# A change to a kernel

A Trainium2 kernel in Tile. Each change is traced through the code before it is run; then its result is given, and at the end why.

## The inputs

From the reference program:

~~~python
D_MODEL = 1024
BATCH = 1
SEQ = 1024
DEPTH = 1
DEC_BATCH = 1
DEC_SEQ = 512
PAST_LEN = 128
HEAD_DIM = 64
DIL_PAIRS = ((128, 1), (512, 4), (2048, 16))
HEADS_PER_DIL = 4
N_ATTN_HEADS = HEADS_PER_DIL * len(DIL_PAIRS)
ATTN_WIDTH = N_ATTN_HEADS * HEAD_DIM
N_GMLP_GROUPS = 4
GMLP_GROUP_DIM = 64
GMLP_WIDTH = N_GMLP_GROUPS * GMLP_GROUP_DIM
GMLP_CHUNK = 128
MIX_WIDTH = ATTN_WIDTH + GMLP_WIDTH
IN_WIDTH = 3 * ATTN_WIDTH + 2 * GMLP_WIDTH
D_FF = ((-(-8 * D_MODEL // 3) + 255) // 256) * 256
N_MOD = 6
RMS_EPS = 1e-6
LN_EPS = 1e-5
NEG_INF = -1e30
kernel_name = "hybrid_dilated_attn_gmlp_encoder"
_drawn_inputs = setup_inputs
def setup_inputs(seed: int = 0) -> dict:
    key = jax.random.key(seed)
    ks = jax.random.split(key, 18)
    f32 = jnp.float32
    nrm = lambda k, shape, s: jax.random.normal(k, shape, f32) * s
    gain = lambda k, shape: 1.0 + 0.02 * jax.random.normal(k, shape, f32)
    return {
        "x_prompt": jax.random.normal(ks[0], (BATCH, SEQ, D_MODEL), f32),
        "x_sample": jax.random.normal(ks[1], (DEC_BATCH, DEC_SEQ, D_MODEL), f32),
        "c_prompt": jax.random.normal(ks[2], (BATCH, D_MODEL), f32),
        "c_sample": jax.random.normal(ks[3], (DEC_BATCH, D_MODEL), f32),
        "w_ada": nrm(ks[4], (DEPTH, D_MODEL, N_MOD * D_MODEL), 0.5 * D_MODEL ** -0.5),
        "b_ada": nrm(ks[5], (DEPTH, N_MOD * D_MODEL), 0.02),
        "g_pre_mix": gain(ks[6], (DEPTH, D_MODEL)),
        "w_in": nrm(ks[7], (DEPTH, D_MODEL, IN_WIDTH), D_MODEL ** -0.5),
        "w_s": nrm(ks[8], (DEPTH, N_GMLP_GROUPS, GMLP_CHUNK, GMLP_CHUNK), GMLP_CHUNK ** -0.5),
        "b_s": gain(ks[9], (DEPTH, N_GMLP_GROUPS, GMLP_CHUNK)),
        "g_gmlp": gain(ks[10], (DEPTH, GMLP_WIDTH)),
        "w_out": nrm(ks[11], (DEPTH, MIX_WIDTH, D_MODEL), MIX_WIDTH ** -0.5),
        "g_post_mix": gain(ks[12], (DEPTH, D_MODEL)),
        "g_pre_ffn": gain(ks[13], (DEPTH, D_MODEL)),
        "w_gu": nrm(ks[14], (DEPTH, D_MODEL, 2 * D_FF), D_MODEL ** -0.5),
        "w_down": nrm(ks[15], (DEPTH, D_FF, D_MODEL), D_FF ** -0.5),
        "g_post_ffn": gain(ks[16], (DEPTH, D_MODEL)),
    }
def setup_inputs(seed=0):
    import zlib
    import numpy as np
    out = dict(_drawn_inputs(seed))
    spreads = {}
    factors = {'g_pre_mix': 6.865,
     'b_s': 30.847,
     'g_gmlp': 28.344,
     'g_post_mix': 8.0,
     'g_pre_ffn': 19.714,
     'g_post_ffn': 33.803}
    for name, (base, spread) in spreads.items():
        noise = np.random.default_rng([zlib.crc32(name.encode()), seed]).standard_normal(out[name].shape)
        drawn = base * np.exp(spread * noise) if base else spread * noise
        out[name] = __import__('jax').numpy.asarray(drawn.astype(out[name].dtype))
    for name, factor in factors.items():
        out[name] = (out[name] * factor).astype(out[name].dtype)
    return out
~~~

## The kernel

This version passes the check below.

~~~python
import math
from contextlib import ExitStack
import numpy as np
import concourse.bass as bass
import concourse.tile as tile
from concourse import bass_isa, mybir
F32 = mybir.dt.float32
F32R = mybir.dt.float32r
I32 = mybir.dt.int32
AF = mybir.ActivationFunctionType
ALU = mybir.AluOpType
AX = mybir.AxisListType
PSUM = bass.MemoryType.PSUM
DRAM = bass.MemoryType.DRAM
RED = bass_isa.ReduceOp
D = 1024
KC = 8
NG = 3
TG = 512
DFF = 2816
NJ = DFF // 128
RMS_EPS = 1e-6
LN_EPS = 1e-5
NEG = -1e30
GELU_C = math.sqrt(2.0 / math.pi)
GELU_A = 0.044715
RSQRT_MAGIC = 0x5F3759DF
def alibi(h):
    return float(np.float32(2.0) ** (np.float32(-8.0) * np.float32(h + 1) / np.float32(12)))
def distance_tables():
    k = np.arange(128)[:, None]
    out = []
    w = np.arange(256)[None, :]
    d = np.abs(w - 64 - k)
    out.append(np.where(d <= 64, -d, NEG))
    for b in (-1, 0, 1):
        n = np.arange(128)[None, :]
        d = np.abs(2 * (n - k) + b)
        out.append(np.where(d <= 64, -4 * d, NEG))
    n = np.arange(128)[None, :]
    d = np.abs(n - k)
    out.append(np.where((n - k) % 2 == 0, -8 * d, NEG))
    out.append(np.where((n - k) % 4 == 0, -4 * d, NEG))
    return np.concatenate([np.asarray(o, np.float32) for o in out], axis=1)
def v3(ap, w):
    return ap.rearrange("p (a b) -> p a b", b=w)
def weave(a, b):
    todo = [a, b]
    while todo:
        g = todo.pop(0)
        try:
            next(g)
        except StopIteration:
            continue
        todo.append(g)
        yield
class Group:
    def __init__(self, halves, st, c):
        self.halves = halves
        self.n = TG * len(halves)
        self.st = st
        self.nt = self.n // 128
        self.c = c
class Layer:
    def __init__(self, tc, ctx, a):
        self.tc = tc
        self.nc = tc.nc
        self.a = a
        self.P = Group([0, 1], 8, 0)
        self.S = Group([2], 4, 1)
        pool = lambda name, **kw: ctx.enter_context(tc.tile_pool(name=name, bufs=1, **kw))
        self.cp = pool("cp")
        self.sb = pool("sb")
        self.ps = pool("ps", space=PSUM)
        self.dr = pool("dr", space=DRAM)
        self.mix = self.dr.tile([NG, KC, 128, TG], F32, name="mix")
        self.x1 = self.dr.tile([NG, 128, KC, TG], F32, name="x1")
        self.h = {}
        self.rs2 = {}
        self.pending = []
        self.wlo = 0
        self.ready = {}
        self.ada_due = -RATE[3]
        self.back = []
        self.ada = iter(())
    BUFS = dict(wraw=4, whl=4, h=16, sc=5, qk=4, v=5, st=3, vm=2, pp=2, ta=3, tb=2, tj=1, xc=2, acc=2, rs=2, rq=4, gs=2)
    def t(self, tag, shape, dt=F32):
        return self.sb.tile(shape, dt, tag=tag, name=tag, bufs=self.BUFS[tag])
    def t4(self, tag, dt=F32):
        return self.t(tag, [128, 1024], dt)
    def t2(self, tag, dt=F32):
        return self.t(tag, [128, 512], dt)
    PBUFS = dict(mm=4, st=2, pv=2)
    def p(self, tag):
        return self.ps.tile([128, 512], F32, tag="p" + tag, name="p" + tag, bufs=self.PBUFS[tag])
    def tick(self, n):
        if n < 0:
            self.flush()
        while n and self.back:
            if next(self.back[0], self) is self:
                self.back.pop(0)
            else:
                n -= 1
    def flush(self):
        todo, self.pending = self.pending, []
        with self.tc.high_priority(offset=EARLY["s"]):
            for f in todo:
                f()
    def split(self, hi, lo, src, eng=None):
        self.nc.scalar.copy(hi, src)
        (eng or self.nc.vector).tensor_tensor(out=lo, in0=src, in1=hi.bitcast(F32), op=ALU.subtract)
    def weights(self, src, n=1024, share=0):
        ws = []
        for o in range(0, n, 512):
            e = min(512, n - o)
            w = self.t("whl", [128, 2, 512], F32R)
            raw = self.t2("wraw")
            self.nc.sync.dma_start(out=raw[:, :e], in_=src[:, o:o + e])
            self.wlo = (self.wlo + share) % 4
            eng = self.nc.gpsimd if self.wlo < share else self.nc.vector
            self.split(w[:, 0, :e], w[:, 1, :e], raw[:, :e], eng)
            ws.append(w)
        return ws
    def mm(self, out, lhsT, rhs, start, stop=True):
        self.nc.tensor.matmul(out, lhsT, rhs, start=start, stop=stop, skip_group_check=True)
    def mm3(self, out, w, kcs, hs, first=True, last=True):
        n = len(kcs)
        for i, (k, hk) in enumerate(zip(kcs, hs)):
            o = slice(128 * (k % 4), 128 * (k % 4) + 128)
            wh, wl = w[k // 4][:, 0, o], w[k // 4][:, 1, o]
            self.mm(out, wh, hk[:, 0], first and i == 0, False)
            self.mm(out, wh, hk[:, 1], False, False)
            self.mm(out, wl, hk[:, 0], False, last and i == n - 1)
    def rsqrt(self, y, v, t, ss, scale, eps):
        nc = self.nc
        nc.vector.tensor_scalar(out=v, in0=ss, scalar1=scale, scalar2=eps, op0=ALU.mult, op1=ALU.add)
        nc.vector.tensor_scalar(out=y.bitcast(I32), in0=v.bitcast(I32), scalar1=1, scalar2=None,
                                op0=ALU.arith_shift_right)
        nc.vector.tensor_scalar(out=y.bitcast(I32), in0=y.bitcast(I32), scalar1=-1, scalar2=RSQRT_MAGIC,
                                op0=ALU.mult, op1=ALU.add)
        for _ in range(3):
            nc.vector.tensor_tensor(out=t, in0=y, in1=y, op=ALU.mult)
            nc.vector.scalar_tensor_tensor(out=t, in0=v, scalar=-0.5, in1=t, op0=ALU.mult, op1=ALU.mult)
            nc.vector.scalar_tensor_tensor(out=y, in0=t, scalar=1.5, in1=y, op0=ALU.add, op1=ALU.mult)
    def square_sum(self, squares):
        nc = self.nc
        acc = self.t2("acc")
        for i, sq in enumerate(squares):
            if i == 0:
                sq(acc)
            else:
                t = self.t2("ta")
                sq(t)
                nc.vector.tensor_tensor(out=acc, in0=acc, in1=t, op=ALU.add)
        return acc
    def rms_slow(self, ss):
        self.nc.gpsimd.partition_all_reduce(ss, ss, channels=128, reduce_op=RED.add)
        y = self.t("rs", [128, 512])
        self.rsqrt(y, self.t2("tb"), self.t2("tb"), ss, 1.0 / D, RMS_EPS)
        return y
    def rms(self, ss, keep=True):
        with self.tc.high_priority(offset=EARLY["r"]):
            return self.rms_now(ss, keep)
    def rms_now(self, ss, keep):
        nc = self.nc
        n = ss.shape[-1] // 128
        ps = self.p("st")
        for i in range(n):
            self.mm(ps[:, 2 * i:2 * i + 2], ss[:, 128 * i:128 * i + 128], self.ones.broadcast_to((128, 2)), i == 0)
        y = self.t("rq", [128, 4])[:, :n]
        nc.vector.tensor_scalar(out=y, in0=ps[:, 0:2 * n:2], scalar1=1.0 / D, scalar2=RMS_EPS, op0=ALU.mult, op1=ALU.add)
        nc.gpsimd.tensor_tensor(out=y, in0=y, in1=self.half8[:, :n], op=ALU.pow)
        return self.spread(y, keep) if keep is not None else y
    def spread(self, y, keep):
        nc = self.nc
        n = y.shape[-1]
        dg = self.t2("tb")
        ps = self.p("st")
        for i in range(n):
            o = slice(128 * i, 128 * i + 128)
            nc.scalar.activation(dg[:, o], self.ident, AF.Copy, scale=y[:, i:i + 1])
            self.mm(ps[:, o], self.ones.broadcast_to((128, 128)), dg[:, o], i == 0)
        if not keep:
            return ps
        rs = self.t("rs", [128, 512])
        nc.scalar.copy(rs, ps)
        return rs
    def load_chunk(self, src, tag="xc"):
        x = self.t2(tag)
        self.nc.sync.dma_start(out=x, in_=src)
        return x
    def constants(self):
        nc, a, cp = self.nc, self.a, self.cp
        self.par = cp.tile([128, 96], F32, name="par")
        nc.sync.dma_start(out=self.par, in_=a["par"])
        self.cst = cp.tile([128, 128 + 896], F32, name="cst")
        nc.scalar.dma_start(out=self.cst[:, 0:128], in_=a["cst"][:, 0:128])
        c = self.cst
        self.ident = c[:, 0:128]
        o = 128
        self.D0, self.D1, self.D2 = c[:, o:o + 256], c[:, o + 256:o + 640], c[:, o + 640:o + 768]
        self.D2s = c[:, o + 768:o + 896]
        p = self.par
        self.gains = [p[:, 8 * i:8 * i + 8] for i in range(4)]
        self.b_ada = p[:, 32:80].rearrange("p (m k) -> p m k", k=8)
        cT = v3(p[:, 80:96], 2)
        self.mod = cp.tile([128, 6, 8, 2], F32, name="mod")
        self.G = [cp.tile([128, 8, 2], F32, name=f"G{i}") for i in range(4)]
        self.part = cp.tile([128, 8, 2], F32, name="part")
        self.sbc = cp.tile([128, 2, 512], F32, name="sbc")
        self.ones = cp.tile([128, 1], F32, name="ones")
        nc.gpsimd.memset(self.ones, 1.0)
        self.half8 = cp.tile([128, 8], F32, name="half8")
        nc.gpsimd.memset(self.half8, -0.5)
        self.sil = cp.tile([128, 8, 2], F32, name="sil")
        th = cp.tile([128, 8, 2], F32, name="th")
        nc.scalar.activation(th, cT, AF.Tanh, scale=0.5)
        nc.vector.scalar_tensor_tensor(out=th, in0=th, scalar=1.0, in1=cT, op0=ALU.add, op1=ALU.mult)
        nc.vector.tensor_scalar(out=self.sil, in0=th, scalar1=0.5, scalar2=None, op0=ALU.mult)
    def gmlp_constants(self):
        wraw = self.t2("xc")
        self.nc.sync.dma_start(out=wraw, in_=self.a["ws"])
        self.wsp = self.t("v", [128, 4, 2, 128], F32R)
        self.split(self.wsp[:, :, 0], self.wsp[:, :, 1], v3(wraw, 128))
        self.row = self.t("vm", [128, 264])
        self.nc.sync.dma_start(out=self.row, in_=self.a["row"])
    def finish_mod(self, m, ks):
        nc = self.nc
        for g in range(2):
            nc.vector.tensor_tensor(out=self.mod[:, m, ks, g], in0=self.mod[:, m, ks, g],
                                    in1=self.b_ada[:, m, ks], op=ALU.add)
            i, gain, one = {1: (0, 0, 1.0), 2: (1, 1, 0.0), 4: (2, 2, 1.0), 5: (3, 3, 0.0)}.get(m, (None,) * 3)
            if i is not None:
                nc.vector.scalar_tensor_tensor(out=self.G[i][:, ks, g], in0=self.mod[:, m, ks, g], scalar=one,
                                               in1=self.gains[gain][:, ks], op0=ALU.add, op1=ALU.mult)
    def ada_first(self):
        nc = self.nc
        z = []
        for i in range(2):
            t = self.t("v", [128, 4, 256])
            nc.vector.memset(t, 0.0)
            nc.vector.tensor_copy(t[:, :, 96:98], self.sil[:, 4 * i:4 * i + 4])
            z.append(t)
        for ch in range(4):
            ps = self.p("st")
            for pc in range(4):
                w = self.t("h", [128, 2, 4, 128])
                nc.sync.dma_start(out=w, in_=self.a["wada1"][ch, pc])
                for k2 in range(2):
                    kc = 2 * pc + k2
                    for q in range(4):
                        self.mm(ps[:, 0:128], z[kc // 4][:, kc % 4, 96 - 32 * q:224 - 32 * q], w[:, k2, q],
                                kc == 0 and q == 0, kc == 7 and q == 3)
            tr = self.t2("pp")
            nc.vector.transpose(out=tr[:, 0:128], in_=ps[:, 0:128])
            ks = slice(2 * ch, 2 * ch + 2)
            nc.vector.tensor_copy(self.mod[:, 0:2, ks, :],
                                  tr[:, 0:128].rearrange("p (m k i) -> p m k i", m=2, k=2)[:, :, :, 0:2])
            self.finish_mod(0, ks)
            self.finish_mod(1, ks)
            yield
    def ada_rest(self, ms):
        nc = self.nc
        for hf in range(2):
            for g in range(2):
                t = self.t2("tj")
                s = self.sbc[:, g]
                nc.sync.dma_start(out=s, in_=self.a["crow"][:, g, 512 * hf:512 * hf + 512])
                nc.scalar.activation(t, s, AF.Tanh, scale=0.5)
                nc.vector.scalar_tensor_tensor(out=s, in0=t, scalar=1.0, in1=s, op0=ALU.add, op1=ALU.mult)
                nc.vector.tensor_scalar(out=s, in0=s, scalar1=0.5, scalar2=None, op0=ALU.mult)
            for m in ms:
                for kc in range(8):
                    w = self.t2("wraw")
                    nc.sync.dma_start(out=w, in_=self.a["wada2"][m - 2, kc, :, 512 * hf:512 * hf + 512])
                    for g in range(2):
                        o = self.part[:, kc, g:g + 1] if hf else self.mod[:, m, kc, g:g + 1]
                        nc.vector.scalar_tensor_tensor(out=w if g else self.t2("tj"), in0=w, scalar=1.0,
                                                       in1=self.sbc[:, g], op0=ALU.mult, op1=ALU.mult, accum_out=o)
                    yield
                if hf:
                    nc.vector.tensor_tensor(out=self.mod[:, m], in0=self.mod[:, m], in1=self.part, op=ALU.add)
                    self.finish_mod(m, slice(0, 8))
    def x_stats(self, load):
        nc = self.nc
        def sq(kc):
            def f(out):
                nc.scalar.activation(out, load(kc), AF.Square)
            return f
        return self.rms(self.square_sum([sq(kc) for kc in range(KC)]))
    def x_stats_behind(self, load, rs, gi):
        nc = self.nc
        acc = self.t2("acc")
        for kc in range(KC):
            x = load(kc)
            if kc == 0:
                nc.scalar.activation(acc, x, AF.Square)
            else:
                nc.scalar.activation(x, x, AF.Square)
                nc.vector.tensor_tensor(out=acc, in0=acc, in1=x, op=ALU.add)
            yield
        rs[gi] = self.rms(acc)
    def alongside(self, g):
        self.back.insert(0, weave(self.back.pop(0), g) if self.back else g)
    def modulate(self, load, rs, G, sh, c, hs, eng=None):
        nc = self.nc
        for kc in range(KC):
            x = load(kc)
            t = self.t2("tb")
            nc.vector.tensor_tensor(out=t, in0=x, in1=rs, op=ALU.mult)
            h = self.t("h", [128, 2, 512], F32R)
            nc.scalar.activation(t, t, AF.Identity, bias=sh[:, kc, c:c + 1], scale=G[:, kc, c:c + 1])
            self.split(h[:, 0], h[:, 1], t, eng)
            hs.append(h)
            yield
    def chunks(self, src):
        return lambda kc: self.load_chunk(src[:, kc])
    def resident(self, src, tags):
        ts = []
        for i, tag in enumerate(tags):
            t = self.t(tag, [128, 2, 512])
            self.nc.sync.dma_start(out=t, in_=src[:, 2 * i:2 * i + 2])
            ts.append(t)
        return lambda kc: ts[kc // 2][:, kc % 2]
    def make_h(self, gi, rs, load, eng=None):
        self.h[gi] = []
        return self.modulate(load, rs, self.G[0], self.mod[:, 0], 0 if gi < 2 else 1, self.h[gi], eng)
    def project(self, grp, tiles, steps, between=None):
        ws = [self.ready.pop(ti, None) or self.weights(self.a["win"][ti], share=SHARE[grp.c]) for ti, _, _ in tiles]
        for hf, gi in enumerate(grp.halves):
            if hf and between:
                between()
            for w, (_, evac, after) in zip(ws, tiles):
                ps = self.p("mm")
                self.mm3(ps, w, range(KC), self.h[gi])
                self.flush()
                with self.tc.high_priority(offset=EARLY["e"]):
                    evac(hf, ps)
                self.tick(steps)
                if hf == len(grp.halves) - 1:
                    self.pending.append(after)
        self.more_ada(len(tiles) * RATE[grp.c])
    def more_ada(self, n):
        self.ada_due += n
        while self.ada_due >= 1:
            self.ada_due -= 1
            next(self.ada, None)
    def qk_tile(self, grp, s, g, sc):
        nc = self.nc
        n, st = grp.n, grp.st
        qhl = []
        def evac(hf, ps):
            if not qhl:
                qhl.extend(self.t4("qk", F32R) for _ in range(3))
            Q, H, L = qhl
            def dst(t, r):
                if g == 0:
                    return t[r, 512 * hf:512 * hf + 512]
                k = 512 // st
                return t[r, :n].rearrange("p (c n) -> p c n", c=st)[:, :, k * hf:k * hf + k]
            def src(r):
                return ps[r] if g == 0 else ps[r].rearrange("p (n c) -> p c n", c=st)
            lo, up = slice(0, 64), slice(64, 128)
            nc.scalar.activation(dst(Q, lo), src(lo), AF.Copy, scale=0.125)
            nc.vector.scalar_tensor_tensor(out=dst(Q, up), in0=src(lo), scalar=0.125, in1=dst(Q, lo).bitcast(F32),
                                           op0=ALU.mult, op1=ALU.subtract)
            nc.scalar.copy(dst(H, up), src(up))
            nc.vector.tensor_tensor(out=dst(L, lo), in0=src(up), in1=dst(H, up).bitcast(F32), op=ALU.subtract)
            nc.scalar.copy(dst(H, lo), src(up))
            nc.scalar.copy(dst(L, up), dst(L, lo).bitcast(F32))
        return s * 3 + g, evac, lambda: self.scores(grp, s, g, qhl, sc)
    def window(self, grp, T):
        lo, hi = 128 * T - 64, 128 * T + 192
        return max(lo, 0), min(hi, grp.n), lo
    def biased(self, out, table, slope, ps):
        self.nc.vector.scalar_tensor_tensor(out=out, in0=table, scalar=slope, in1=ps, op0=ALU.mult, op1=ALU.add)
    def scores(self, grp, s, g, qhl, sc):
        Q, H, L = qhl
        sc = sc[g]
        slope = alibi(4 * g + s)
        nt, n = grp.nt, grp.n
        if g == 0:
            for j in range(nt // 2):
                ps = self.p("st")
                for i in range(2):
                    T = 2 * j + i
                    q0, q1, base = self.window(grp, T)
                    o = ps[:, 256 * i + q0 - base:256 * i + q1 - base]
                    self.mm(o, H[:, 128 * T:128 * T + 128], Q[:, q0:q1], i == 0)
                    self.mm(o, L[:, 128 * T:128 * T + 128], Q[:, q0:q1], False)
                dst = sc[j // 2][:, 512 * (j % 2):512 * (j % 2) + 512]
                e0 = 64 if j == 0 else 0
                e1 = 192 if j == nt // 2 - 1 else 256
                if e0 == 0 and e1 == 256:
                    self.biased(v3(dst, 256), self.D0[:, None, :].broadcast_to((128, 2, 256)), slope, v3(ps, 256))
                else:
                    self.biased(dst[:, e0:256], self.D0[:, e0:256], slope, ps[:, e0:256])
                    self.biased(dst[:, 256:256 + e1], self.D0[:, 0:e1], slope, ps[:, 256:256 + e1])
        elif g == 1 and grp is self.P:
            Qv = Q.rearrange("p (b r n) -> p r b n", b=2, r=4)
            for r in range(4):
                ps = self.p("st")
                for bk in range(2):
                    c = r + 4 * bk
                    o = ps[:, 256 * bk:256 * bk + 256]
                    self.mm(o, H[:, 128 * c:128 * c + 128], Qv[:, r], bk == 0)
                    self.mm(o, L[:, 128 * c:128 * c + 128], Qv[:, r], False)
                for bk in range(2):
                    o = 512 * (r % 2) + 256 * bk
                    self.biased(sc[r // 2][:, o:o + 256], self.D1[:, 128 - 128 * bk:384 - 128 * bk], slope,
                                ps[:, 256 * bk:256 * bk + 256])
        else:
            if g == 2:
                tab = self.D2 if grp is self.P else self.D2s
            else:
                tab, slope = self.D0[:, 64:192], 4.0 * slope
            for b in range(grp.st // 4):
                ps = self.p("st")
                for i in range(4):
                    c = 4 * b + i
                    o = ps[:, 128 * i:128 * i + 128]
                    self.mm(o, H[:, 128 * c:128 * c + 128], Q[:, 128 * c:128 * c + 128], i == 0)
                    self.mm(o, L[:, 128 * c:128 * c + 128], Q[:, 128 * c:128 * c + 128], False)
                self.biased(v3(sc[:, 512 * b:512 * b + 512], 128),
                            tab[:, None, :].broadcast_to((128, 4, 128)), slope, v3(ps, 128))
    def v_tile(self, grp, ti, strided, out):
        nc = self.nc
        vT = []
        def evac(hf, ps):
            if not vT:
                vT.append(self.t4("vm"))
            nc.scalar.copy(vT[0][:, 512 * hf:512 * hf + 512], ps)
        def after():
            out.extend(self.t("v", [128, 8, 128], F32R) for _ in range(2))
            for b in range(grp.nt // 4):
                ps = self.p("st")
                for i in range(4):
                    T = 4 * b + i
                    src = vT[0][:, T:grp.n:grp.st] if strided else vT[0][:, 128 * T:128 * T + 128]
                    nc.tensor.transpose(ps[:, 128 * i:128 * i + 128], src, self.ident)
                pv = v3(ps, 128)
                for j in range(2):
                    o = out[j][:, 4 * b:4 * b + 4]
                    self.split(o[:, :, 0:64], o[:, :, 64:128], pv[:, :, 64 * j:64 * j + 64])
        return ti, evac, after
    def natural(self, grp, t):
        if grp is self.P:
            return (t.rearrange("p (n b r) -> p r b n", b=2, r=4), t.rearrange("p (n c) -> p c n", c=8))
        v = t[:, :512].rearrange("p (n c) -> p c n", c=4)
        return v, v
    def reduce_keys(self, grp, sc, op, x):
        nc = self.nc
        tt = lambda o, i0, i1: nc.vector.tensor_tensor(out=o, in0=i0, in1=i1, op=op)
        n = grp.n
        s0 = sc[0]
        m = len(s0)
        vs = [t.rearrange("p (t h w) -> p t h w", h=2, w=128) for t in s0]
        nc.vector.tensor_copy(x[:, 0:64], s0[0][:, 64:128])
        nc.vector.tensor_copy(x[:, n - 64:n], s0[-1][:, 896:960])
        for i in range(m):
            o = 64 + 512 * i
            tt(v3(x[:, o:o + 384], 128), vs[i][:, 0:3, 1], vs[i][:, 1:4, 0])
            if i + 1 < m:
                tt(x[:, o + 384:o + 512], vs[i][:, 3, 1], vs[i + 1][:, 0, 0])
        yield
        x1, x2 = self.natural(grp, x)
        if grp is self.P:
            for i in range(2):
                v = sc[1][i].rearrange("p (r k b n) -> p r k b n", k=2, b=2, n=128)
                for bk in range(2):
                    tt(x1[:, 2 * i:2 * i + 2], x1[:, 2 * i:2 * i + 2], v[:, :, bk])
                yield
            tt(x2, x2, v3(sc[2], 128))
        else:
            for i in range(2):
                tt(x1, x1, v3(sc[1 + i], 128))
        yield
    def minus_max(self, grp, sc, M):
        nc = self.nc
        def sub(o, m):
            nc.vector.tensor_tensor(out=o, in0=o, in1=m, op=ALU.subtract)
        n = grp.n
        s0 = sc[0]
        for i, t in enumerate(s0):
            v = t.rearrange("p (t h w) -> p t h w", h=2, w=128)
            q = 512 * i
            if i == 0:
                sub(t[:, 64:128], M[:, 0:64])
                sub(v[:, 1:4, 0], v3(M[:, q + 64:q + 448], 128))
            else:
                sub(v[:, 0:4, 0], v3(M[:, q - 64:q + 448], 128))
            if i == len(s0) - 1:
                sub(v[:, 0:3, 1], v3(M[:, q + 64:q + 448], 128))
                sub(t[:, 896:960], M[:, n - 64:n])
            else:
                sub(v[:, 0:4, 1], v3(M[:, q + 64:q + 576], 128))
            e0, e1 = (64 if i == 0 else 0), (960 if i == len(s0) - 1 else 1024)
            nc.scalar.activation(t[:, e0:e1], t[:, e0:e1], AF.Exp)
            yield
        M1, M2 = self.natural(grp, M)
        if grp is self.P:
            for i in range(2):
                v = sc[1][i].rearrange("p (r k b n) -> p r k b n", k=2, b=2, n=128)
                for bk in range(2):
                    sub(v[:, :, bk], M1[:, 2 * i:2 * i + 2])
                nc.scalar.activation(sc[1][i], sc[1][i], AF.Exp)
                yield
            sub(v3(sc[2], 128), M2)
            nc.scalar.activation(sc[2], sc[2], AF.Exp)
            yield
        else:
            for i in range(2):
                sub(v3(sc[1 + i], 128), M1)
                nc.scalar.activation(sc[1 + i], sc[1 + i], AF.Exp)
                yield
    def softmax(self, grp, sc, out):
        nc = self.nc
        n, m = grp.n, grp.n // 2
        x = self.t4("st")
        yield from self.reduce_keys(grp, sc, ALU.max, x)
        M = self.t4("st")
        nc.gpsimd.partition_all_reduce(M[:, :n], x[:, :n], channels=128, reduce_op=RED.max)
        yield
        yield from self.minus_max(grp, sc, M)
        den = self.t4("st")
        yield from self.reduce_keys(grp, sc, ALU.add, den)
        R = self.t4("st")
        nc.gpsimd.partition_all_reduce(R[:, :n], den[:, :n], channels=128, reduce_op=RED.add)
        out.append(R)
        yield
    def invert(self, grp, R):
        nc = self.nc
        n, m = grp.n, grp.n // 2
        f = self.t2("tb")
        nc.scalar.copy(f[0:64, :m], R[0:64, :m])
        nc.scalar.copy(f[64:128, :m], R[64:128, m:n])
        nc.vector.reciprocal(out=f[:, :m], in_=f[:, :m])
        nc.scalar.copy(R[0:64, :m], f[0:64, :m])
        nc.scalar.copy(R[0:64, m:n], f[64:128, :m])
    def split_p(self, src):
        pp = self.t("pp", [128, 2, 512], F32R)
        n = src.shape[-1]
        with self.tc.high_priority(offset=EARLY["p"]):
            self.split(pp[:, 0, :n], pp[:, 1, :n], src, self.nc.gpsimd)
        return pp
    def weighted(self, pv, out, R):
        nc = self.nc
        t = self.t2("tb")
        nc.scalar.copy(t[0:64], pv[64:128])
        nc.vector.tensor_tensor(out=t[0:64], in0=pv[0:64], in1=t[0:64], op=ALU.add)
        nc.gpsimd.tensor_tensor(out=out, in0=t[0:64] if len(out.shape) == 2 else self.like(t[0:64], out),
                                in1=R, op=ALU.mult)
    def like(self, t, out):
        if len(out.shape) == 3:
            return t.rearrange("p (a b) -> p a b", a=out.shape[1])
        return t.rearrange("p (a b c) -> p a b c", a=out.shape[1], b=out.shape[2])
    def store_mix(self, grp, s, g, mt):
        nc = self.nc
        o = 64 * (s % 2)
        for hf, gi in enumerate(grp.halves):
            nc.sync.dma_start(out=self.mix[gi, 2 * g + s // 2, o:o + 64, :], in_=mt[0:64, 512 * hf:512 * hf + 512])
    def values(self, grp, s, sc, rr, vs):
        n, nt = grp.n, grp.nt
        pvs = [self.p("pv") for _ in grp.halves]
        seen = set()
        def group0(j, pp, e0):
            for i in range(2):
                T = 2 * j + i
                q0, q1, base = self.window(grp, T)
                for b in range(len(pvs)):
                    a0, a1 = max(q0, 512 * b), min(q1, 512 * b + 512)
                    if a0 >= a1:
                        continue
                    for part in range(2):
                        c0 = 256 * i + a0 - base - e0
                        self.mm(pvs[b][:, a0 - 512 * b:a1 - 512 * b], vs(0)[:, T], pp[:, part, c0:c0 + a1 - a0],
                                b not in seen)
                        seen.add(b)
        last = None
        for j in range(nt // 2):
            t = sc[0][j // 2]
            o = 512 * (j % 2)
            e0 = 64 if j == 0 else 0
            e1 = 448 if j == nt // 2 - 1 else 512
            pp = self.split_p(t[:, o + e0:o + e1])
            if last:
                group0(*last)
            last = (j, pp, e0)
            yield
        group0(*last)
        yield
        R = rr[0]
        self.invert(grp, R)
        mt = self.t4("vm")
        for b in range(len(pvs)):
            self.weighted(pvs[b], mt[0:64, 512 * b:512 * b + 512], R[0:64, 512 * b:512 * b + 512])
            yield
        self.store_mix(grp, s, 0, mt)
        R1, R2 = self.natural(grp, R)
        for g in (1, 2):
            mt = self.t4("vm")
            m1, m2 = self.natural(grp, mt)
            if g == 1 and grp is self.P:
                for i in range(2):
                    pv = self.p("pv")
                    pps = []
                    for r in range(2):
                        pps.append(self.split_p(sc[1][i][:, 512 * r:512 * r + 512]))
                        yield
                    for r, pp in enumerate(pps):
                        for bk in range(2):
                            for part in range(2):
                                self.mm(pv[:, 256 * r:256 * r + 256], vs(1)[:, 2 * i + r + 4 * bk],
                                        pp[:, part, 256 * bk:256 * bk + 256], r == 0 and bk == 0 and part == 0)
                    yield
                    self.weighted(pv, m1[0:64, 2 * i:2 * i + 2], R1[0:64, 2 * i:2 * i + 2])
                    yield
            else:
                for b in range(grp.st // 4):
                    pv = self.p("pv")
                    pp = self.split_p(sc[g][:, 512 * b:512 * b + 512])
                    yield
                    for i in range(4):
                        for part in range(2):
                            self.mm(pv[:, 128 * i:128 * i + 128], vs(g)[:, 4 * b + i],
                                    pp[:, part, 128 * i:128 * i + 128], i == 0 and part == 0)
                    yield
                    self.weighted(pv, m2[0:64, 4 * b:4 * b + 4], R2[0:64, 4 * b:4 * b + 4])
                    yield
            self.store_mix(grp, s, g, mt)
    def attention_slot(self, grp, s, keep, steps, between=None):
        sc = {}
        tiles = []
        for g in range(3):
            if grp is self.P:
                sc[g] = [self.t4("sc") for _ in range(2)] if g < 2 else self.t4("sc")
            elif g == 0:
                sc[0] = [self.t4("sc")]
            elif g == 1:
                both = self.t4("sc")
                sc[1], sc[2] = both[:, 0:512], both[:, 512:1024]
            tiles.append(self.qk_tile(grp, s, g, sc))
        v12 = []
        def behind():
            rr = []
            yield from self.softmax(grp, sc, rr)
            while not v12:
                yield
            yield from self.values(grp, s, sc, rr, lambda g: v0[s % 2] if g == 0 else v12[g - 1])
        scored = tiles[-1][2]
        def after():
            scored()
            self.back.append(behind())
        tiles[-1] = tiles[-1][:2] + (after,)
        if s % 2 == 0:
            keep[0] = []
            tiles.append(self.v_tile(grp, 16 + s // 2, False, keep[0]))
        v0 = keep[0]
        tiles.append(self.v_tile(grp, 12 + s, True, v12))
        if grp is self.P and s == 0:
            tiles = [tiles[i] for i in FIRST]
            tiles[:2] = [tiles[:2]]
            tiles[1:] = [[t] for t in tiles[1:]]
        else:
            tiles = [[t] for t in tiles]
        if between:
            tiles[-2:] = [tiles[-2] + tiles[-1]]
        for t in tiles:
            self.project(grp, t, steps, between if t is tiles[-1] else None)
    def gelu2(self, ps, tag):
        nc = self.nc
        t = self.t2(tag)
        nc.scalar.activation(t, ps, AF.Square)
        nc.scalar.activation(t, t, AF.Copy, bias=GELU_C, scale=GELU_A * GELU_C)
        nc.vector.tensor_tensor(out=t, in0=t, in1=ps, op=ALU.mult)
        nc.scalar.activation(t, t, AF.Tanh)
        nc.vector.scalar_tensor_tensor(out=t, in0=t, scalar=1.0, in1=ps, op0=ALU.add, op1=ALU.mult)
        return t
    def gmlp(self, gi, steps):
        nc = self.nc
        self.gmlp_constants()
        wv = [self.weights(self.a["wgv"][i], share=SHARE[2]) for i in range(2)]
        ws = []
        for b in range(2):
            ps = self.p("mm")
            for i in range(2):
                T = 2 * b + i
                for kc in range(KC):
                    hk = self.h[gi][kc][:, :, 128 * T:128 * T + 128]
                    wk = wv[kc // 4][kc % 4 // 2][:, :, 256 * (kc % 2):256 * (kc % 2) + 256]
                    o = ps[:, 256 * i:256 * i + 256]
                    self.mm(o, hk[:, 0], wk[:, 0], i == 0 and kc == 0)
                    self.mm(o, hk[:, 1], wk[:, 0], False)
                    self.mm(o, hk[:, 0], wk[:, 1], False)
            self.flush()
            ws.append(self.gelu2(ps, "ta"))
            self.tick(steps)
        vhs = []
        for b in range(2):
            w = ws[b]
            w3 = v3(w, 64)
            st = self.t("gs", [128, 2, 8])
            nc.vector.tensor_reduce(out=st[:, 0], in_=w3, op=ALU.add, axis=AX.X)
            nc.vector.tensor_scalar(out=st[:, 0], in0=st[:, 0], scalar1=1.0 / 64, scalar2=None, op0=ALU.mult)
            bc = lambda t: t[:, :, None].broadcast_to((128, 8, 64))
            nc.vector.tensor_tensor(out=w3, in0=w3, in1=bc(st[:, 0]), op=ALU.subtract)
            sq = self.p("st")
            nc.scalar.activation(sq, w, AF.Square)
            nc.vector.tensor_reduce(out=st[:, 1], in_=v3(sq, 64), op=ALU.add, axis=AX.X)
            nc.vector.tensor_scalar(out=st[:, 1], in0=st[:, 1], scalar1=1.0 / 64, scalar2=4.0 * LN_EPS,
                                    op0=ALU.mult, op1=ALU.add)
            nc.gpsimd.tensor_tensor(out=st[:, 1], in0=st[:, 1], in1=self.half8, op=ALU.pow)
            nc.vector.tensor_tensor(out=w3, in0=w3, in1=bc(st[:, 1]), op=ALU.mult)
            vh = self.t("pp", [128, 8, 2, 64], F32R)
            self.split(vh[:, :, 0], vh[:, :, 1], w3)
            vhs.append(vh)
        us = []
        for j in range(2):
            w = self.weights(self.a["win"][18 + j], share=SHARE[2])
            ps = self.p("mm")
            self.mm3(ps, w, range(KC), self.h[gi])
            us.append(self.gelu2(ps, "acc"))
        cc = self.t("st", [128, 2, 512])
        for T in range(4):
            pv = self.p("st")
            for g in range(4):
                lhsT = vhs[T // 2][:, 4 * (T % 2) + g].rearrange("p a b -> p (a b)")
                for part in range(2):
                    self.mm(pv[:, 128 * g:128 * g + 128], lhsT, self.wsp[:, g, part], g == 0 and part == 0)
            t = self.t2("ta")
            nc.scalar.copy(t[0:64], pv[64:128])
            pq = pv.rearrange("p (j g t) -> p j g t", j=2, g=2)
            tq = t.rearrange("p (j g t) -> p j g t", j=2, g=2)
            for g2 in range(2):
                nc.vector.tensor_tensor(out=cc[64 * g2:64 * g2 + 64, :, 128 * T:128 * T + 128],
                                        in0=pq[0:64, :, g2], in1=tq[0:64, :, g2], op=ALU.add)
        for j in range(2):
            nc.vector.scalar_tensor_tensor(
                out=v3(cc[:, j], 128), in0=v3(cc[:, j], 128), scalar=self.row[:, 256 + j:257 + j],
                in1=self.row[:, None, 128 * j:128 * j + 128].broadcast_to((128, 4, 128)),
                op0=ALU.mult, op1=ALU.add)
            nc.vector.scalar_tensor_tensor(out=us[j], in0=cc[:, j], scalar=0.5, in1=us[j], op0=ALU.mult, op1=ALU.mult)
            nc.sync.dma_start(out=self.mix[gi, 6 + j], in_=us[j])
        self.tick(2 * steps)
    def post(self, gi, product, G, xsrc, dst, follow, steps):
        nc = self.nc
        c = 0 if gi < 2 else 1
        last = gi == NG - 1 and not follow
        ys = []
        def sq(mt):
            def f(out):
                ps = product(mt)
                if mt % 2 == 0:
                    ys.append(self.t("sc", [128, 2, 512]))
                nc.scalar.activation(ys[-1][:, mt % 2], ps, AF.Copy, scale=G[:, mt, c:c + 1])
                nc.scalar.activation(out, ps, AF.Square)
                self.tick(steps)
            return f
        xs = self.resident(xsrc, ["h"] * 4) if last else None
        ss = self.square_sum([sq(mt) for mt in range(KC)])
        def fin(mt, rs):
            def f(out):
                y = ys[mt // 2][:, mt % 2]
                x = xs(mt) if last else self.load_chunk(xsrc[:, mt], "pp")
                nc.vector.tensor_tensor(out=y, in0=y, in1=rs, op=ALU.mult)
                eng = nc.gpsimd if last and mt % 2 == 0 and mt < 7 else nc.vector
                eng.tensor_tensor(out=y, in0=y, in1=x, op=ALU.add)
                nc.sync.dma_start(out=dst[:, mt], in_=y)
                if out is not None:
                    nc.scalar.activation(out, y, AF.Square)
            return f
        def behind():
            rs = self.rms(ss, keep=follow) if follow or last else self.rms_slow(ss)
            yield
            fs = [fin(mt, rs) for mt in range(KC)]
            if follow:
                t = self.t2("acc")
                for i, f in enumerate(fs):
                    if i == 0:
                        f(t)
                    else:
                        t1 = self.t2("tb")
                        f(t1)
                        nc.vector.tensor_tensor(out=t, in0=t, in1=t1, op=ALU.add)
                    yield
                self.rs2[gi] = self.rms(t, keep=None)
            else:
                for f in fs:
                    f(None)
                    yield
        self.back.append(behind())
    def mix_in(self, gi, hs):
        for kc in range(KC):
            x = self.load_chunk(self.mix[gi, kc])
            h = self.t("h", [128, 2, 512], F32R)
            self.split(h[:, 0], h[:, 1], x, self.nc.gpsimd)
            hs.append(h)
            yield
    def out_proj(self, gi, hs, steps):
        def product(mt):
            w = self.weights(self.a["wout"][mt], share=SHARE[3])
            ps = self.p("mm")
            self.mm3(ps, w, range(KC), hs)
            self.flush()
            self.more_ada(RATE[2])
            return ps
        self.post(gi, product, self.G[1], self.a["x"][gi], self.x1[gi], True, steps)
    HID = ["v"] * 5 + ["qk"] * 4 + ["st"] * 3 + ["vm"] * 2 + ["h"] * 8
    def ffn_in(self, gi, hs):
        yield from self.modulate(self.chunks(self.x1[gi]), self.spread(self.rs2[gi], True), self.G[2], self.mod[:, 3],
                                 0 if gi < 2 else 1, hs, self.nc.gpsimd)
    def ffn(self, gi, h2, nxt):
        nc = self.nc
        hid = []
        for j in range(NJ):
            if j >= 4:
                next(self.ada, None)
            ps = []
            for i in range(2):
                w = self.weights(self.a["wgu"][2 * j + i])
                p = self.p("mm")
                self.mm3(p, w, range(KC), h2)
                ps.append(p)
            t = self.t2("ta")
            nc.scalar.activation(t, ps[0], AF.Tanh, scale=0.5)
            nc.vector.scalar_tensor_tensor(out=t, in0=t, scalar=1.0, in1=ps[0], op0=ALU.add, op1=ALU.mult)
            nc.vector.scalar_tensor_tensor(out=t, in0=t, scalar=0.5, in1=ps[1], op0=ALU.mult, op1=ALU.mult)
            h = self.t(self.HID[j], [128, 2, 512], F32R)
            self.split(h[:, 0], h[:, 1], t)
            hid.append(h)
            self.tick(1)
        if nxt is not None:
            self.back.append(self.ffn_in(gi + 1, nxt))
        def product(mt):
            ps = self.p("mm")
            for k0 in range(0, NJ, 8):
                n = min(8, NJ - k0)
                w = self.weights(self.a["wdn"][mt, :, 128 * k0:128 * (k0 + n)], 128 * n)
                self.mm3(ps, w, range(n), hid[k0:k0 + n], k0 == 0, k0 + n == NJ)
            return ps
        self.post(gi, product, self.G[3], self.x1[gi], self.a["y"][gi], False, 2)
    def run(self):
        self.constants()
        ada = self.ada_first()
        next(ada)
        load = [self.resident(self.a["x"][0], ["st", "st", "st", "qk"])]
        next(ada)
        rs = {0: self.x_stats(load[0])}
        next(ada)
        for ti in [(0, 1, 2, 16, 12)[i] for i in FIRST[:2]]:
            self.ready[ti] = self.weights(self.a["win"][ti], share=SHARE[0])
        next(ada)
        load.append(self.resident(self.a["x"][1], ["v", "v", "v", "vm"]))
        self.back.append(self.make_h(0, rs[0], load[0], self.nc.gpsimd))
        self.tick(-1)
        self.nc.sync.dma_start(out=self.cst[:, 128:], in_=self.a["cst"][:, 128:])
        self.back.append(self.make_h(1, self.x_stats(load[1]), load[1], self.nc.gpsimd))
        self.tick(-1)
        self.ada = self.ada_rest((2, 3, 4))
        keep = {}
        def next_group():
            self.alongside(self.make_h(2, rs[2], self.chunks(self.a["x"][2]), H2ENG and self.nc.gpsimd))
            self.tick(NT)
        for s in range(4):
            if s == XS:
                self.alongside(self.x_stats_behind(self.chunks(self.a["x"][2]), rs, 2))
            self.attention_slot(self.P, s, keep, 4, next_group if s == 3 else None)
            if s in GM:
                self.gmlp(GM.index(s), GS)
        hs = [[], [], []]
        for s in range(4):
            if s == 3:
                self.back.append(self.mix_in(0, hs[0]))
            self.attention_slot(self.S, s, keep, 6)
            if s == GM2:
                self.gmlp(2, GS)
        self.tick(-1)
        self.back.append(self.mix_in(1, hs[1]))
        self.out_proj(0, hs[0], 4)
        self.back.append(self.mix_in(2, hs[2]))
        self.out_proj(1, hs[1], 4)
        for _ in self.ada:
            pass
        h2 = [[], [], []]
        self.back.append(weave(self.back.pop(), self.ffn_in(0, h2[0])))
        self.out_proj(2, hs[2], 4)
        self.tick(-1)
        self.ada = self.ada_rest((5,))
        for gi in range(NG):
            self.ffn(gi, h2[gi], h2[gi + 1] if gi + 1 < NG else None)
        self.tick(-1)
SHARE = (4, 2, 2, 2)
RATE = (1.25, 1, 1, 4)
XS = 3
FIRST = (3, 4, 0, 1, 2)
H2ENG = False
EARLY = dict(e=1, r=1, s=1, p=1)
GM = (0, 2)
GM2 = 2
GS = 4
NT = 8
def lay_out(inp):
    f = lambda n: np.asarray(inp[n])
    a = {}
    x = np.concatenate([f("x_prompt").reshape(-1, D), f("x_sample").reshape(-1, D)], 0)
    a["x"] = x.reshape(NG, TG, KC, 128).transpose(0, 3, 2, 1)
    cols = lambda v: v.reshape(-1, 128).T
    c = np.stack([f("c_prompt").reshape(D), f("c_sample").reshape(D)], 1)
    a["par"] = np.concatenate(
        [cols(f(n).reshape(-1)) for n in ("g_pre_mix", "g_post_mix", "g_pre_ffn", "g_post_ffn", "b_ada")]
        + [c.reshape(KC, 128, 2).transpose(1, 0, 2).reshape(128, 16)], 1)
    a["cst"] = np.concatenate([np.eye(128, dtype=np.float32), distance_tables()], 1)
    bs = f("b_s")[0].reshape(2, 2, 1, 128)
    bs = np.broadcast_to(bs, (2, 2, 64, 128)).transpose(1, 2, 0, 3).reshape(128, 256)
    gm = f("g_gmlp").reshape(2, 128).T
    a["row"] = np.concatenate([bs, gm, np.zeros((128, 6), np.float32)], 1)
    a["ws"] = f("w_s")[0].transpose(2, 0, 1).reshape(128, 512)
    wa = f("w_ada")[0].reshape(KC, 128, 6, KC, 128)
    w1 = wa[:, :, 0:2].reshape(4, 2, 128, 2, 4, 2, 4, 32)
    a["wada1"] = w1.transpose(4, 0, 2, 1, 6, 3, 5, 7).reshape(4, 4, 128, 2, 4, 128)
    a["wada2"] = wa[:, :, 2:6].reshape(D, 4, KC, 128).transpose(1, 2, 3, 0)
    a["crow"] = np.broadcast_to(c.T.reshape(1, 2, D), (128, 2, D))
    wi = f("w_in")[0]
    mt = lambda w: w.reshape(-1, 128, w.shape[1]).transpose(1, 0, 2).reshape(128, -1)
    hd = lambda b, h: wi[:, b + 64 * h:b + 64 * h + 64]
    tiles = [np.concatenate([hd(0, 4 * g + s), hd(768, 4 * g + s)], 1) for s in range(4) for g in range(3)]
    tiles += [np.concatenate([hd(1536, 4 + s), hd(1536, 8 + s)], 1) for s in range(4)]
    tiles += [np.concatenate([hd(1536, s), hd(1536, s + 1)], 1) for s in (0, 2)]
    tiles += [wi[:, 2304 + 128 * j:2432 + 128 * j] for j in range(2)]
    a["win"] = np.stack([mt(t) for t in tiles])
    a["wgv"] = np.stack([mt(wi[512 * i:512 * i + 512, 2560:2816]) for i in range(2)])
    wo = f("w_out")[0]
    a["wout"] = np.stack([mt(wo[:, 128 * i:128 * i + 128]) for i in range(8)])
    wg = f("w_gu")[0]
    a["wgu"] = np.stack([mt(wg[:, b + 128 * j:b + 128 * j + 128]) for j in range(NJ) for b in (0, DFF)])
    wd = f("w_down")[0]
    a["wdn"] = np.stack([mt(wd[:, 128 * i:128 * i + 128]) for i in range(8)])
    return {k: np.ascontiguousarray(v) for k, v in a.items()}
def build(tc, a):
    with ExitStack() as ctx:
        Layer(tc, ctx, a).run()
def kernel(**inputs):
    import concourse.bacc as bacc
    from concourse.bass_utils import run_bass_kernel_spmd
    a = lay_out(inputs)
    nc = bacc.Bacc("TRN2", target_bir_lowering=False, num_devices=1)
    aps = {k: nc.dram_tensor("in_" + k, v.shape, mybir.dt.from_np(v.dtype), kind="ExternalInput").ap()
           for k, v in a.items()}
    aps["y"] = nc.dram_tensor("out_y", (NG, 128, KC, TG), F32, kind="ExternalOutput").ap()
    with tile.TileContext(nc, schedule_with_timeline_sim=True) as tc:
        build(tc, aps)
    r = run_bass_kernel_spmd(nc, [{"in_" + k: v for k, v in a.items()}], core_ids=[0])
    y = np.asarray(r.results[0]["out_y"]).transpose(0, 3, 2, 1).reshape(NG * TG, D)
    return (np.ascontiguousarray(y[:1024]).reshape(1, 1024, D), np.ascontiguousarray(y[1024:]).reshape(1, 512, D))
~~~

## The check

Each version is built for the chip and then run in the instruction-level simulator with its race detector on. The run must end, and the outputs must be finite and agree with the reference within bounds. A version can fail by a data race, a semaphore race, a deadlock, NaN or inf, wrong values, a read of memory that it has not written, or a refusal by the build. The simulator fills memory that was never written with NaN and refuses most reads of bytes that still belong to an earlier tile. Tile gives a tile its slot at its first write; tiles of one tag take their slots in the order in which the code first writes them, while other ready work may be reordered; a deadlock over slots is found when the kernel is built.

## Change 1, to the kernel above

~~~diff
--- before.py
+++ after.py
@@ -290,7 +290,7 @@
         return self.rms(self.square_sum([sq(kc) for kc in range(KC)]))
     def x_stats_behind(self, load, rs, gi):
         nc = self.nc
-        acc = self.t2("acc")
+        acc = self.t2("rs")
         for kc in range(KC):
             x = load(kc)
             if kc == 0:
@@ -891,7 +891,7 @@
         self.tick(-1)
 SHARE = (4, 2, 2, 2)
 RATE = (1.25, 1, 1, 4)
-XS = 3
+XS = 2
 FIRST = (3, 4, 0, 1, 2)
 H2ENG = False
 EARLY = dict(e=1, r=1, s=1, p=1)
~~~

### Trace

1. Hunk 1: the accumulator of `x_stats_behind` moves from tag `acc` (2 slots) to `rs` (2 slots), same [128,512] F32 shape. Hunk 2: `XS` goes from 3 to 2, so the generator is woven into `self.back` before `attention_slot(self.P, 2, ...)`. Tags it then touches in slot 2: `xc`, `rs`, `rq`, `tb` and PSUM `pst`.

2. Does `rs` run out? `rs[0]` and `rs[1]` finish with `make_h` at the two `tick(-1)` calls. The new accumulator takes one slot and `spread`'s `rs` the other; the accumulator is read only by `rms_now`'s matmuls. The next `rs` comes from `post`, after `make_h(2)`. Two tiles fit two slots. The first `activation(acc, x, AF.Square)` writes the whole tile before any read.

3. Is `rs[2]` set before `next_group` at s=3? The generator has 8 yields and finishes in slot 2, so no KeyError arises.

4. The weave slows `behind()` of slot 1, so its position is needed. Yields for P: `softmax` 4+1+5+4+1=15; `values` 4+1 (to 20), two `weighted` (22), g=1 8 (30), g=2 6 (36). `behind(0)` gets 16 in `gmlp(0)`, and 24 more in slot 1's first six halves, so it ends. `behind(1)` is appended at the flush in slot 1's last tile and gets 8 steps.

5. Slot 2 under the weave, 4 ticks per half. Flush in tile 1 half 0, after 8 ticks: `behind(1)` is at 12, x_stats at 4; `scores(2, g=0)` is emitted. Flush in tile 2 half 0, after 16 ticks: `behind(1)` is at 16, x_stats at its 8th yield; `scores(2, g=1)` is emitted. Tick 17 runs one more `behind` step; the next resumes x_stats, which emits `self.rms(acc)`. `invert` of `behind(1)` comes only after yield 20. Code order is thus: `scores(2,1)`, then `rms`, then `invert` and `weighted` of slot 1.

6. Slots of `sc`: 5, all held by slot 1 (2+2+1). The two tiles of `scores(2,0)` take the old `sc[0]` pair; their last reads are the four `split_p` calls, needing only `pp`, `ppv` and existing values. No blockage there.

7. `scores(2,1)` needs two more. `sc[1][0]` of slot 1 is released after `split_p` for i=0, r=0,1, which fit the two `pp` slots once `group0` is done. So r=0,1 can write. For r=2, `sc[r // 2]` is the second tile and needs old `sc[1][1]` or `sc[2]`. Both are read by later `split_p` calls, whose `pp` slots wait for the i=0 matmuls into `pv = self.p("pv")`. `PBUFS` gives pv=2, and both belong to `pvs`, released only by `weighted`.

8. Can `weighted` run first? It and `invert` before it take `tb` tiles. `spread` in `rms` takes `dg = self.t2("tb")` earlier in code order, and first writes of one tag keep that order. So `invert`'s `f` waits for `dg`, whose write `activation(dg[:, o], ..., scale=y...)` needs `y`, from `ps = self.p("st")` in `rms_now`.

9. Does that `ps` get a bank? `st=2` in PSUM, and r=2 and r=3 of `scores(2,1)` precede it. They hold both banks until `biased` reads them, and `biased` for r=2 has no `sc` slot. The ring closes: r=2 `biased` → old `sc` → `pp` → `pv` → `weighted` → `tb` after `dg` → `rms` `pst` → r=2 `biased`. Reordering other ready work cannot help, since every link is a slot or a same-tag order.

10. Does the same ring exist with `XS = 3`? There, after 16 woven ticks in slot 3, `behind(2)` stands at 20+8=28: `invert`, both `weighted` and all g=1 `split_p` calls are already emitted before the `scores(3,1)` flush and before `rms`. The order differs, so no ring forms. In slot 2 it has no `rms` at all, and `behind(1)` is at 24 by the g=1 flush.

11. `v` tiles: the new pair is written after 32 ticks, when `behind(1)` is past 20; no extra wait. The operands stay legal: only the tag changed.

12. Weighing: the `rs` move itself is sound; the earlier start places `rms` between `scores(2,1)` and slot 1's `invert`, giving a slot cycle independent of timing. It should be found when the kernel is built.

Verdict before the run: it deadlocks (chance of passing: 7 in 100).

### Result

The version deadlocked.

~~~text
DeadlockException: Deadlock detected!
Tile xc_3375 (needed by I-3376, InstDMACopy from kernel.py::190) is waiting for a slot of tag 'xc' (without tag= or offset=, a tile's tag is its name) of pool 'sb' (bufs=2); all of that tag's slots are held by xc_2580, xc_3367.
Tile pp_2395 (needed by I-2396, InstTensorCopy from kernel.py::110) is waiting for a slot of tag 'pp' (without tag= or offset=, a tile's tag is its name) of pool 'sb' (bufs=2); all of that tag's slots are held by pp_2309, pp_2312.
Tile pst_2217 (needed by I-2218, InstMatmult from kernel.py::125) is waiting for a slot of tag 'pst' (without tag= or offset=, a tile's tag is its name) of pool 'ps' (bufs=2); all of that tag's slots are held by pst_2187, pst_2194.
Tile sc_1875 (needed by I-2192, InstTensorScalarPtr from kernel.py::376) is waiting for a slot of tag 'sc' (without tag= or offset=, a tile's tag is its name) of pool 'sb' (bufs=5); all of that tag's slots are held by sc_1337, sc_1338, sc_1872, sc_1873, sc_1874.
Tile ppv_2308 (needed by I-2382, InstMatmult from kernel.py::125) is waiting for a slot of tag 'ppv' (without tag= or offset=, a tile's tag is its name) of pool 'ps' (bufs=2); all of that tag's slots are held by ppv_2124, ppv_2125.
Tile pmm_2607 (needed by I-2608, InstMatmult from kernel.py::125) is waiting for a slot of tag 'pmm' (without tag= or offset=, a tile's tag is its name) of pool 'ps' (bufs=4); all of that tag's slots are held by pmm_2335, pmm_2401, pmm_2469, pmm_2536.
Tile whl_2789 (needed by I-2792, InstTensorCopy from kernel.py::110) is waiting for a slot of tag 'whl' (without tag= or offset=, a tile's tag is its name) of pool 'sb' (bufs=4); all of that tag's slots are held by whl_2587, whl_2592, whl_2597, whl_2602.
Tile wraw_2975 (needed by I-2976, InstDMACopy from kernel.py::118) is waiting for a slot of tag 'wraw' (without tag= or offset=, a tile's tag is its name) of pool 'sb' (bufs=4); all of that tag's slots are held by wraw_2790, wraw_2795, wraw_2831, wraw_2836.
[cut]
~~~

## Trying a fix

Step 9 closes this ring: `sc_1875` is r=2's destination, `pst_2187` and `pst_2194` hold both banks, `pst_2217` is likely `rms_now`'s, and `ppv_2308` waits on `ppv_2124` and `ppv_2125`. `XS = 2` with the weave sets it off; `rms` must follow `behind(1)`, which queueing supplies.

~~~diff
--- before.py
+++ after.py
@@ -864,5 +864,5 @@
         for s in range(4):
             if s == XS:
-                self.alongside(self.x_stats_behind(self.chunks(self.a["x"][2]), rs, 2))
+                self.back.append(self.x_stats_behind(self.chunks(self.a["x"][2]), rs, 2))
             self.attention_slot(self.P, s, keep, 4, next_group if s == 3 else None)
             if s in GM:
~~~

`behind(1)` has 28 steps left and regains its old pace; the statistics then take ticks 29 to 36 of slot 2's 40, and `rms` follows all of its `tb` and `sc` uses. `behind(2)` is 8 steps later, about 4 on entering `gmlp(1)` and 20 on entering slot 3, still finished by the `scores(3,1)` flush. `rs[2]` is set in time. The remaining risk is another slot order inside `gmlp(1)`, where `st`, `pp` and `vm` counts appear to fit. Chance of passing: 88 in 100.

The patched version passed the check.

The run confirms that this order builds and passes; it was not run on a chip. The patch cures the fault: `rms` now follows `behind(1)`'s `tb` tiles. Both lines of change 1 stay, but the statistics no longer interleave with `behind(1)`; `behind(2)` starts eight ticks later than before the change. The try's "still finished by the `scores(3,1)` flush" is slightly off: there `behind(2)` is at its 36th and last yield, and its last `store_mix` comes with the next tick. "`rms` must follow `behind(1)`" is too strong: for this ring a place behind `invert` and the two `weighted` of `pvs` is enough. Calling `self.rms(acc)` in `next_group` is another place, untested.

## Why change 1 failed

The rule that decides the case is the check's own: tiles of one tag are first written in code order, while other ready work may be reordered. So the `tb` tile of `invert` cannot overtake `dg` in `spread`, though it is the one that could free the ring. The `tb` link itself is read from the code.

Before the change, `XS = 3` let slot 2's `behind()` emit all its steps before `rms`, and in slot 2 no `rms` was woven at all. The tag `rs` for the accumulator has no part in the ring.

On a chip. The build stops while the instructions are being ordered, so no program exists and nothing reaches a chip.

The trace in hindsight. The verdict was right, and steps 5 to 9 decided it. The result bears out the waits on `sc`, `pst`, `pp` and `ppv`; the `tb` link rests on the code. The patched version keeps the accumulator on `rs`, in line with the two-slot finding.

Step 2, "the accumulator is read only by `rms_now`'s matmuls", is false: `in0=acc` in `x_stats_behind` reads it seven times too. The two-slot finding stands.

Step 10, "`behind(2)` stands at 20+8=28", is false. It has 4 yields in the fourth tile, 8 in the fifth and 16 in `gmlp`, so 28 before slot 3 and 36, its last, after the woven ticks. The conclusion holds more strongly.

Step 9, "every link is a slot or a same-tag order", is too wide. The write of `dg` waits for `y`, and `y` for `ps`, which are data dependences. Reordering cannot break those either, so the ring stands.

To carry over. When a change starts a woven generator earlier, recount the yields of the generator that it is woven with, and check whether its shared-tag tiles now come in code order before the work that frees slots those tiles wait for.
